# Rebalancing the depthwise-convolution taps between ScalarE and GpSimd, interleaving the two short attention units, and reordering the layernorm matmuls

A Trainium2 kernel in raw Bass, reviewed for correctness before it was run.

## The reference

~~~python
import math
import jax, jax.numpy as jnp
from jax import lax
import numpy as np
D_MODEL = 1024
BATCH = 1
SEQ = 512
DEPTH = 1
DEC_BATCH = 1
DEC_SEQ = 32
PAST_LEN = 1024
CHUNK = 64
N_META = 16
CONV_CH = 512
CONV_WIDTH = 31
SB_HEADS = 8
SB_HEAD_DIM = 64
SB_WIDTH = SB_HEADS * SB_HEAD_DIM
MIX_WIDTH = CONV_CH + SB_WIDTH
IN_WIDTH = 2 * CONV_CH + 3 * SB_WIDTH
Q_BLOCK = 128
N_GROUPS = 4
EXPERTS_PER_GROUP = 8
N_EXPERTS = N_GROUPS * EXPERTS_PER_GROUP
TOP_K = 2
D_EXPERT = 256
EPS = 1e-6
kernel_name = 'hymba_conformer_stickbreak_hmoe_stream'
def rmsnorm(x, g):
    xf = x.astype(jnp.float32)
    y = xf * lax.rsqrt(jnp.mean(xf * xf, axis=-1, keepdims=True) + EPS)
    return (y * g.astype(jnp.float32)).astype(x.dtype)
def layernorm(x, g, b):
    xf = x.astype(jnp.float32)
    mu = jnp.mean(xf, axis=-1, keepdims=True)
    var = jnp.mean(jnp.square(xf - mu), axis=-1, keepdims=True)
    y = (xf - mu) * lax.rsqrt(var + EPS)
    return (y * g.astype(jnp.float32) + b.astype(jnp.float32)).astype(x.dtype)
def causal_dwconv(u_hist, w, b):
    y = lax.conv_general_dilated(u_hist, w[:, None, :], window_strides=(1,), padding='VALID',
                                 dimension_numbers=('NWC', 'WIO', 'NWC'),
                                 feature_group_count=CONV_CH)
    return y + b
def sb_block(q, k, v, q_start):
    scale = 1.0 / math.sqrt(SB_HEAD_DIM)
    z = jnp.einsum('bqhd,bkhd->bhqk', q.astype(jnp.float32), k.astype(jnp.float32)) * scale
    t = q_start + jnp.arange(q.shape[1])
    s = jnp.arange(k.shape[1])
    vis = s[None, :] < t[:, None]
    log_keep = jnp.where(vis, jax.nn.log_sigmoid(-z), 0.0)
    later = lax.cumsum(log_keep, axis=3, reverse=True) - log_keep
    w = jnp.where(vis, jnp.exp(jax.nn.log_sigmoid(z) + later), 0.0)
    return jnp.einsum('bhqk,bkhd->bqhd', w, v.astype(jnp.float32))
def stick_breaking(q, k, v, q_start):
    tq = q.shape[1]
    outs = []
    for s0 in range(0, tq, Q_BLOCK):
        s1 = min(s0 + Q_BLOCK, tq)
        n_keys = q_start + s1
        outs.append(sb_block(q[:, s0:s1], k[:, :n_keys], v[:, :n_keys], q_start + s0))
    return jnp.concatenate(outs, axis=1)
def head_rmsnorm(o, g):
    y = o * lax.rsqrt(jnp.mean(o * o, axis=-1, keepdims=True) + EPS)
    b, t = o.shape[0], o.shape[1]
    return y.reshape(b, t, SB_WIDTH) * g.astype(jnp.float32)
def hier_moe(h, w_rg, b_rg, w_re, b_re, w_e_in, w_e_out):
    b, t, d = h.shape
    hf = h.reshape(b * t, d)
    lg = (hf @ w_rg).astype(jnp.float32) + b_rg.astype(jnp.float32)
    p_g = jax.nn.softmax(lg, axis=-1)
    g_sel = jnp.argmax(lg, axis=-1)
    p_g_sel = jnp.max(p_g, axis=-1, keepdims=True)
    le = ((hf @ w_re).astype(jnp.float32) + b_re.astype(jnp.float32)).reshape(-1, N_GROUPS, EXPERTS_PER_GROUP)
    le_sel = jnp.einsum('nge,ng->ne', le, jax.nn.one_hot(g_sel, N_GROUPS, dtype=jnp.float32))
    p_e = jax.nn.softmax(le_sel, axis=-1)
    top_p, top_i = lax.top_k(p_e, TOP_K)
    top_p = top_p / jnp.sum(top_p, axis=-1, keepdims=True)
    expert_id = g_sel[:, None] * EXPERTS_PER_GROUP + top_i
    gates = jnp.sum(jax.nn.one_hot(expert_id, N_EXPERTS, dtype=jnp.float32)
                    * (p_g_sel * top_p)[..., None], axis=1)
    out = jnp.zeros((b * t, d), jnp.float32)
    for e in range(N_EXPERTS):
        gu = hf @ w_e_in[e]
        act = jax.nn.silu(gu[:, :D_EXPERT]) * gu[:, D_EXPERT:]
        out = out + gates[:, e:e + 1] * (act @ w_e_out[e]).astype(jnp.float32)
    return out.astype(h.dtype).reshape(b, t, d)
def layer(x, conv_hist, k_past, v_past, p):
    (g_mix, w_in, conv_w, conv_b, ln_g, ln_b, g_sb, w_out,
     g_ffn, w_rg, b_rg, w_re, b_re, w_e_in, w_e_out) = p
    b, t, _ = x.shape
    h = rmsnorm(x, g_mix)
    proj = h @ w_in
    a_val, a_gate, q, k, v = jnp.split(
        proj, [CONV_CH, 2 * CONV_CH, 2 * CONV_CH + SB_WIDTH, 2 * CONV_CH + 2 * SB_WIDTH], axis=-1)
    u = a_val * jax.nn.sigmoid(a_gate)
    u_hist = jnp.concatenate([conv_hist, u], axis=1)
    a_out = jax.nn.silu(layernorm(causal_dwconv(u_hist, conv_w, conv_b), ln_g, ln_b))
    q = q.reshape(b, t, SB_HEADS, SB_HEAD_DIM)
    k = k.reshape(b, t, SB_HEADS, SB_HEAD_DIM)
    v = v.reshape(b, t, SB_HEADS, SB_HEAD_DIM)
    if k_past is None:
        k_all, v_all, q_start = k, v, 0
    else:
        k_all = jnp.concatenate([k_past, k], axis=1)
        v_all = jnp.concatenate([v_past, v], axis=1)
        q_start = k_past.shape[1]
    b_out = head_rmsnorm(stick_breaking(q, k_all, v_all, q_start), g_sb).astype(x.dtype)
    x = x + jnp.concatenate([a_out, b_out], axis=-1) @ w_out
    x = x + hier_moe(rmsnorm(x, g_ffn), w_rg, b_rg, w_re, b_re, w_e_in, w_e_out)
    return x, k, v, u_hist[:, -(CONV_WIDTH - 1):]
def setup_inputs(seed: int = 0) -> dict:
    key = jax.random.key(seed)
    ks = jax.random.split(key, 24)
    f32 = jnp.float32
    nrm = lambda k, shape, s: jax.random.normal(k, shape, f32) * s
    return {
        'x_prompt': nrm(ks[0], (BATCH, SEQ, D_MODEL), 1.0),
        'x_sample': nrm(ks[1], (DEC_BATCH, DEC_SEQ, D_MODEL), 1.0),
        'cache_k': nrm(ks[2], (DEPTH, DEC_BATCH, PAST_LEN, SB_HEADS, SB_HEAD_DIM), 1.0),
        'cache_v': nrm(ks[3], (DEPTH, DEC_BATCH, PAST_LEN, SB_HEADS, SB_HEAD_DIM), 1.0),
        'cache_conv': nrm(ks[4], (DEPTH, DEC_BATCH, CONV_WIDTH - 1, CONV_CH), 0.5),
        'meta_tokens': nrm(ks[5], (N_META, D_MODEL), 1.0),
        'g_mix': 1.0 + nrm(ks[6], (DEPTH, D_MODEL), 0.02),
        'w_in': nrm(ks[7], (DEPTH, D_MODEL, IN_WIDTH), D_MODEL ** -0.5),
        'conv_w': nrm(ks[8], (DEPTH, CONV_WIDTH, CONV_CH), CONV_WIDTH ** -0.5),
        'conv_b': nrm(ks[9], (DEPTH, CONV_CH), 0.02),
        'conv_ln_g': 1.0 + nrm(ks[10], (DEPTH, CONV_CH), 0.02),
        'conv_ln_b': nrm(ks[11], (DEPTH, CONV_CH), 0.02),
        'g_sb': 1.0 + nrm(ks[12], (DEPTH, SB_WIDTH), 0.02),
        'w_out': nrm(ks[13], (DEPTH, MIX_WIDTH, D_MODEL), MIX_WIDTH ** -0.5),
        'g_ffn': 1.0 + nrm(ks[14], (DEPTH, D_MODEL), 0.02),
        'w_router_group': nrm(ks[15], (DEPTH, D_MODEL, N_GROUPS), D_MODEL ** -0.5),
        'b_router_group': nrm(ks[16], (DEPTH, N_GROUPS), 0.01),
        'w_router_expert': nrm(ks[17], (DEPTH, D_MODEL, N_EXPERTS), D_MODEL ** -0.5),
        'b_router_expert': nrm(ks[18], (DEPTH, N_EXPERTS), 0.01),
        'w_expert_in': nrm(ks[19], (DEPTH, N_EXPERTS, D_MODEL, 2 * D_EXPERT), D_MODEL ** -0.5),
        'w_expert_out': nrm(ks[20], (DEPTH, N_EXPERTS, D_EXPERT, D_MODEL), D_EXPERT ** -0.5),
        'g_final': 1.0 + nrm(ks[21], (D_MODEL,), 0.02),
    }
def reference(x_prompt, x_sample, cache_k, cache_v, cache_conv, meta_tokens,
              g_mix, w_in, conv_w, conv_b, conv_ln_g, conv_ln_b, g_sb, w_out,
              g_ffn, w_router_group, b_router_group, w_router_expert, b_router_expert,
              w_expert_in, w_expert_out, g_final):
    meta = jnp.broadcast_to(meta_tokens[None].astype(x_prompt.dtype), (x_prompt.shape[0], N_META, D_MODEL))
    xp = jnp.concatenate([meta, x_prompt], axis=1)
    xs = x_sample
    kp_l, vp_l, cp_l, ks_l, vs_l, cs_l = [], [], [], [], [], []
    for l in range(DEPTH):
        p = (g_mix[l], w_in[l], conv_w[l], conv_b[l], conv_ln_g[l], conv_ln_b[l], g_sb[l], w_out[l],
             g_ffn[l], w_router_group[l], b_router_group[l], w_router_expert[l], b_router_expert[l],
             w_expert_in[l], w_expert_out[l])
        zero_hist = jnp.zeros((xp.shape[0], CONV_WIDTH - 1, CONV_CH), xp.dtype)
        xp, kp, vp, cp = layer(xp, zero_hist, None, None, p)
        xs, ksn, vsn, csn = layer(xs, cache_conv[l], cache_k[l], cache_v[l], p)
        kp_l.append(kp); vp_l.append(vp); cp_l.append(cp)
        ks_l.append(ksn); vs_l.append(vsn); cs_l.append(csn)
    y_prompt = rmsnorm(xp, g_final)[:, N_META:]
    y_sample = rmsnorm(xs, g_final)
    new_k_prompt = jnp.stack(kp_l)
    new_v_prompt = jnp.stack(vp_l)
    new_conv_prompt = jnp.stack(cp_l)
    new_k_sample = jnp.stack(ks_l)
    new_v_sample = jnp.stack(vs_l)
    new_conv_sample = jnp.stack(cs_l)
    return (y_prompt, y_sample, new_k_prompt, new_v_prompt, new_conv_prompt,
            new_k_sample, new_v_sample, new_conv_sample)
_drawn_inputs = setup_inputs
def setup_inputs(seed=0):
    import zlib
    import numpy as np
    out = dict(_drawn_inputs(seed))
    spreads = {}
    factors = {'conv_ln_b': 3.663,
     'g_ffn': 2.726,
     'b_router_group': 8.0,
     'b_router_expert': 4.091,
     'g_final': 2.749}
    for name, (base, spread) in spreads.items():
        noise = np.random.default_rng([zlib.crc32(name.encode()), seed]).standard_normal(out[name].shape)
        drawn = base * np.exp(spread * noise) if base else spread * noise
        out[name] = __import__('jax').numpy.asarray(drawn.astype(out[name].dtype))
    for name, factor in factors.items():
        out[name] = (out[name] * factor).astype(out[name].dtype)
    return out
~~~

## The kernel before

This version passed the check below.

Parts that the change does not touch are left out, as marked.

~~~python
from contextlib import ExitStack
import concourse.bass as bass
from concourse import mybir
ALU = mybir.AluOpType
ACT = mybir.ActivationFunctionType
AX = mybir.AxisListType
F32 = mybir.dt.float32
F32R = mybir.dt.float32r
BF16 = mybir.dt.bfloat16
I32 = mybir.dt.int32
U32 = mybir.dt.uint32
P = 128
D = 1024
KD = D // P
CC = 512
NI = CC // P
HEADS, HD = 8, 64
META, SEQ, TS, PAST = 16, 512, 32, 1024
TP = META + SEQ
S0 = TP + 16
COLS = S0 + TS
HALF = COLS // 2
DENSE = TP + TS
PROJ = DENSE // 2
ROWS = [P, P, P, P, COLS - 4 * P]
NC = len(ROWS)
TAPS = 31
HIST = TAPS - 1
UW = HIST + TP + HIST + TS
US = HIST + TP
EPS = 1e-6
NEG = -1.0e30
NG, EPG, NE, FE = 4, 8, 32, 256
TILE = 64
NTILE = COLS // TILE
BIGF = 65536.0
PAIRS = NE // 2
RING = 3
WI_SLOTS, WO_SLOTS, ROW_BUFS = 7, 7, 1
HALVED = 2
TAPS_EARLY = (10, 13, 13, 9, 9, 9, 9, 9, 13)
WV_PARTS = 4
ROUNDED_AT = {1: 1, 2: 2, 0: 3, 3: 4, 4: 5}
STEP_TAPS = 4
POOL_TAPS = (8, 8, 6)
PRODUCTS = (1, 1, 1, 1, 2, 1, 1, 2, 1, 1, 2, 1, 1, 1, 1, 2, 1, 1, 1, 1, 1, 1)
TURN_LAG, SUM_LAG = 2, 3
SQUARE_LAG, MEANS_LAG, NORM_LAG, OUT_LAG = 4, 4, 6, 7
WSLOTS = 6
WARM = 12
HSLOTS = 3
MORE_TURNED, MORE_XT, MORE_GU, MORE_SIL, MORE_ACT, MORE_ACT_TURNED, MORE_ACT_T, MORE_ROWS, MORE_SCALED = range(1, 10)
MORE = MORE_SCALED
def build(nc, x_prompt, x_sample, cache_k, cache_v, cache_conv, meta, g_mix, w_in, conv_w, conv_b,
          ln_g, ln_b, g_sb, w_out, g_ffn, w_rg, b_rg, w_re, b_re, w_ei, w_eo, g_fin,
          y_p, y_s, nk_p, nv_p, ncv_p, nk_s, nv_s, ncv_s):
    with ExitStack() as ctx:
        def sb(name, shape, dt=F32):
            return ctx.enter_context(nc.sbuf_tensor(name, shape, dt))
        def sem(name):
            return ctx.enter_context(nc.semaphore(name))
        ps = ctx.enter_context(nc.psum_tensor("ps", [P, 8, 512], F32))
        x = sb("x", [P, NC, D])
        def sb_rounded(name, cols):
            with nc.sbuf_tensor(name, [P, cols], F32R) as t:
# ... lines 66 to 80 left out
        negs = sb("negs", [P, 2 * P])
        nones = negs[:, P:2 * P]
        identb = sb("identb", [P, P], BF16)
        later = sb("later", [P, P], BF16)
        tril = sb("tril", [P, P], BF16)
        onesb = sb("onesb", [P, P], BF16)
        vt = sb("vt", [P, 24])
        cwt = sb("cwt", [P, NI, TAPS])
        stat = sb("stat", [P, 48])
        stat_o = sb("stat_o", [P, 4])[:, :]
        stat_h = sb("stat_h", [P, HEADS])[:, :]
        ln_stat = stat[:, 0:NC]
        carry = stat[:, 5:7]
        nhalf = sb("nhalf", [P, 1])
        bias36 = sb("bias36", [P, NG + NE])
        mixt = ht
        qt = qk[:, 0:NI, :]
        kt = qk[:, NI:2 * NI, :]
        h2t = [lowf[:, 4608 + 1024 * b:5632 + 1024 * b].rearrange("p (k t) -> p k t", k=KD) for b in range(2)]
        ckt = cw[:, 0:4096].rearrange("p (i s) -> p i s", i=NI)
        cv = cw[:, 4096:8192].rearrange("p (b c) -> p b c", b=8)
        wout = cw[:, :].rearrange("p (k n) -> p k n", k=8)
        def part(lo, n):
            return big[:, lo:lo + n]
        win = [part(s * 1024, 1024).rearrange("p (k n) -> p k n", k=KD) for s in range(WSLOTS)]
# ... lines 106 to 109 left out
        CW = UW - HIST
# ... lines 111 to 161 left out
        GU_BANK = (2, 3, 7)
# ... lines 163 to 214 left out
        h2_dram = nc.dram_tensor("h2_dram", (COLS, D), F32, kind="Internal").ap()
        tab_dram = nc.dram_tensor("tab_dram", (COLS * NE, 4), F32, kind="Internal").ap()
        y_dram = nc.dram_tensor("y_dram", (2 * COLS, D), F32, kind="Internal").ap()
# ... lines 218 to 330 left out
        y_cleared = sem("y_cleared")
        y_loaded = [sem(f"y_loaded{c}") for c in range(NC)]
        gfn_loaded = sem("gfn_loaded")
        sum_ready = sem("sum_ready")
        ssq3_ready = sem("ssq3_ready")
        yo_ready = sem("yo_ready")
        yo_stored = sem("yo_stored")
        N_CONST = 14
        EARLY_CONST = 9
        def many(qb):
            return [dict(qb=qb, i=i, n=P * qb + P, lo=512 - P * qb - P) for i in range(NI)]
        def few(unit, q0, p0, keys):
            sts = [dict(few=unit, q0=q0, p0=p0, own=True, n=32, lo=keys, src=kt, k0=q0)]
            for k0 in range(keys - 512, -1, -512):
                sts.append(dict(few=unit, q0=q0, p0=p0, own=False, n=512, lo=k0, src=ckt if unit == 0 else kt, k0=k0))
            return sts
        groups = [many(0), few(1, 512, 0, 512) + few(0, S0, 32, PAST), many(1), many(2), many(3)]
        CHUNK_OF = (0, 4, 1, 2, 3)
        order = groups[0] + [dict(ko=0)] + groups[1] + [dict(ko=1)] + groups[2] + [dict(ko=2)] + groups[3] + groups[4]
        NQ = len(order)
        steps = [st for st in order if "n" in st]
        NS = len(steps)
        for s, st in enumerate(steps):
            st["s"] = s
        for q, st in enumerate(order):
            st["q"], st["bank"] = q, 2 * ((NQ - 1 - q) % 2)
        for g, sts in enumerate(groups):
            for n, st in enumerate(sts):
                st.update(g=g, first=n == 0, last=n == len(sts) - 1)
        group_end = [sts[-1]["q"] for sts in groups]
        O_BANK = (6, 7, 6, 7, 6)
# ... lines 362 to 367 left out
        OUT_BANK = (4, 2, 6, 2, 6)
        MEAN_BANK, LN_BANK = 2, 0
# ... lines 370 to 383 left out
        LN_ROOT = NC + NC + 1
        block = ctx.enter_context(nc.Block())
        def by_partition(t, k):
            return t.rearrange("p (q k) -> p k q", k=k)
        def each_further_tile(eng, tile, before=lambda: None):
            eng.wait_ge(ent_ready, 1)
            most = eng.value_load(cnt[0:1, NE:NE + 1], min_val=0, max_val=COLS)
# ... lines 391 to 402 left out
        def _(sp):
# ... lines 404 to 422 left out
            sp.dma_start(x[32:64, 4, :], x_sample[0]).then_inc(x_loaded[4], 16)
            sp.dma_start(convrow[0:TAPS, :], conv_w[0]).then_inc(convw_loaded, 16)
            sp.dma_start(histrow[0:HIST, :], cache_conv[0, 0]).then_inc(hist_loaded, 16)
            starts = []
# ... lines 427 to 430 left out
            for j, lo in enumerate(starts):
# ... lines 432 to 434 left out
                if j >= 16 - 9:
                    r = j - (16 - 9)
                    sp.wait_ge(pool_chain, 1)
                    sp.dma_start(y_dram[P * r:P * r + P, :], zrows).then_inc(y_cleared, 16)
                if j == WSLOTS:
# ... lines 440 to 459 left out
            store_kos(0)
            sp.wait_ge(av_done, groups[1][-1]["s"] + 1)
            sp.dma_start(wout, w_out[0].rearrange("(k p) n -> p k n", p=P)).then_inc(wout_loaded, 16)
            store_kos(1)
            store_kos(2)
            def load_router():
                sp.wait_ge(av_done, NS)
                sp.dma_start(wrt[:, :, 0:NG], w_rg[0].rearrange("(p k) n -> p k n", p=P)).then_inc(router_loaded, 16)
                sp.dma_start(wrt[:, :, NG:], w_re[0].rearrange("(p k) n -> p k n", p=P)).then_inc(router_loaded, 16)
# ... lines 469 to 543 left out
            sp.dma_start(gfn, g_fin.rearrange("(a d) -> a d", a=1).broadcast_to([P, D])).then_inc(gfn_loaded, 16)
            def more(n, e, t):
                sp.wait_ge(more_free, n + 1)
                sp.dma_start(more_tab, tab_dram[bass.ds(t * (TILE * NE), TILE * NE), :].rearrange(
# ... lines 548 to 570 left out
        def _(pool):
            done = [0]
            def const(ins):
                done[0] += 1
                ins.then_inc(const_ready, 1)
            def settled():
                pool.wait_ge(const_ready, done[0])
# ... lines 578 to 597 left out
            def root(t):
                roots[0] += 1
                pool.wait_ge(var_ready, roots[0])
                pool.tensor_tensor(t, t, nhalf[0:t.shape[0], :].broadcast_to(list(t.shape)), ALU.pow).then_inc(rstd_ready, 1)
            for c in range(NC):
                root(stat[0:ROWS[c], 24 + c:25 + c])
            pool.wait_ge(v_done, NC)
            pool.memset(zrows, 0.0).then_inc(pool_chain, 1)
            def tap(n):
                i, j = taps[n]
                last = tap_before[n]
                if last < taps_by_dve:
                    pool.wait_ge(tap_done, last + 1)
                else:
                    pool.wait_ge(pool_tap_done, last - taps_by_dve + 1)
                t = product_of(n)
                pool.wait_ge(product_ready, n - taps_by_dve + 1)
                if j < TAPS - 1:
                    pool.tensor_tensor(conv[:, i, :], t, conv[:, i, :], ALU.add).then_inc(pool_tap_done, 1)
                    return
                pool.tensor_tensor(yc[:, i, 0:TP], t[:, 0:TP], conv[:, i, 0:TP], ALU.add).then_inc(yc_ready, 1)
                pool.tensor_tensor(yc[:, i, S0:COLS], t[:, US:US + TS], conv[:, i, US:US + TS], ALU.add).then_inc(pool_tap_done, 1)
            def head_root(g):
                t = stat_o if g == 1 else stat_h
                roots[0] += 1
                pool.wait_ge(var_ready, roots[0])
                pool.tensor_scalar(t, t, EPS, None, ALU.add).then_inc(head_mean_ready, 1)
                pool.wait_ge(head_mean_ready, g + 1)
                pool.tensor_tensor(t, t, nhalf[:, :].broadcast_to(list(t.shape)), ALU.pow).then_inc(rstd_ready, 1)
            marks = [taps_by_dve]
            for n in POOL_TAPS:
# ... lines 629 to 664 left out
            def gather(g):
# ... lines 666 to 668 left out
                pool.indirect_dma_start(
                    out=xg_of(g), out_offset=None, in_=h2_dram,
                    in_offset=bass.IndirectOffsetOnAxis(ap=rows_of[:, g, 0:1].bitcast(U32), axis=0),
                    bounds_check=COLS - 1, oob_is_err=False).then_inc(gathered_second if g == 1 else gathered[b], 16)
            def scatter(g):
                b = g % ROW_BUFS
# ... lines 675 to 679 left out
                pool.indirect_dma_start(
                    out=y_dram, out_offset=bass.IndirectOffsetOnAxis(ap=rows_of[:, g, 1:2].bitcast(U32), axis=0),
                    in_=yg[b], in_offset=None, bounds_check=2 * COLS - 1,
                    oob_is_err=False).then_inc(scattered[b], 16)
            gather(0)
            gather(1)
# ... lines 686 to 690 left out
            scatter(PAIRS - 2)
            def more(n, e, t):
                pool.wait_ge(more_loaded, n * 48 + 48)
                pool.sem_inc(pool_passed, 1)
# ... lines 695 to 698 left out
                pool.indirect_dma_start(
                    out=xg[0][0:TILE], out_offset=None, in_=h2_dram,
                    in_offset=bass.IndirectOffsetOnAxis(ap=more_in[0:TILE].bitcast(U32), axis=0),
                    bounds_check=COLS - 1, oob_is_err=False).then_inc(more_gathered, 16)
                pool.wait_ge(more_chain, n * MORE + MORE_SCALED)
                pool.sem_inc(pool_passed, 1)
                pool.indirect_dma_start(
                    out=y_dram, out_offset=bass.IndirectOffsetOnAxis(ap=more_out[0:TILE].bitcast(U32), axis=0),
                    in_=yg[0][0:TILE], in_offset=None, bounds_check=2 * COLS - 1,
                    oob_is_err=False).then_inc(more_scattered, 16)
                pool.wait_ge(more_scattered, n * 16 + 16)
                pool.sem_inc(more_free, 1)
            def table():
                for b in range(ROW_BUFS):
                    pool.wait_ge(scattered[b], 16 * len(range(b, PAIRS - 1, ROW_BUFS)))
                pool.memset(fill, BIGF).then_inc(pool_chain, 1)
                pool.wait_ge(pool_chain, 2)
                pool.dma_start(tab_dram.rearrange("(p r) f -> p (r f)", p=P), fill).then_inc(tab_filled, 16)
                pool.wait_ge(tab_filled, 16)
                for k in range(2):
                    for c in range(NC):
                        w = ROWS[c]
                        pool.indirect_dma_start(
                            out=tab_dram, out_offset=bass.IndirectOffsetOnAxis(ap=adr[k][0:w, c:c + 1].bitcast(U32), axis=0),
                            in_=ent[k][0:w, c, :], in_offset=None, bounds_check=COLS * NE - 1,
                            oob_is_err=False).then_inc(tab_stored, 16)
                pool.wait_ge(tab_stored, 16 * 2 * NC)
                pool.sem_inc(more_free, 1)
# ... lines 727 to 731 left out
        def _(pe):
# ... lines 733 to 794 left out
            values(NC - 1, None)
            def product(j, half, k, w, h, first, last):
                cols = slice(PROJ * half, PROJ * half + PROJ)
                return pe.matmul(ps[:, proj_bank(j) + half, 0:PROJ], w[:, k, :], h[:, k, cols], start=first, stop=last,
# ... lines 799 to 893 left out
            def weigh(st):
# ... lines 895 to 897 left out
                    if g < 2:
                        pe.wait_ge(ckt_ready[1], 2)
                    else:
                        pe.wait_ge(mixb_ready, g - 1)
                if "qb" in st:
                    for a in range(2):
                        h = 2 * st["i"] + a
                        for b in range(n // P):
                            mm = pe.matmul(ps[:, O_BANK[g], 64 * h:64 * h + 64], w[:, a, P * b:P * b + P],
                                           v[:, b, 64 * h:64 * h + 64], start=h == 0 and b == 0, stop=True, skip_group_check=True)
                    mm.then_inc(av_done, 1)
                    return
                if st["src"] is ckt and st["k0"] == 512:
                    pe.wait_ge(cv_loaded, 16)
                for b in range(max(1, n // P)):
                    r = slice(st["p0"], st["p0"] + n) if st["own"] else slice(0, P)
                    vals = v[r, 4, :] if st["own"] else (cv if st["src"] is ckt else v)[:, st["k0"] // P + b, :]
                    for a in range(2):
                        for i in range(NI):
                            h = 2 * i + a
                            o = P * st["few"] + 64 * a
                            mm = pe.matmul(ps[32 * i:32 * i + 32, O_BANK[g], o:o + 64], w[r, a, P * b + 32 * i:P * b + 32 * i + 32],
                                           vals[:, 64 * h:64 * h + 64], start=st["first"] and a == 0, stop=True, skip_group_check=True)
                mm.then_inc(av_done, 1)
            def turn_out(g):
                pe.wait_ge(onorm_ready, g + 1)
# ... lines 924 to 937 left out
            def mean():
# ... lines 939 to 943 left out
                mm.then_inc(mean_done, 1)
            def variance():
                pe.wait_ge(w_ready, NS)
                pe.wait_ge(sums_ready, 2)
# ... lines 948 to 951 left out
                mm.then_inc(var_done, 1)
            def spread():
                pe.wait_ge(rstd_ready, LN_ROOT)
                for c in range(NC):
# ... lines 956 to 965 left out
            LATE = (4, 5, 6, 7, 0, 1, 2, 3)
# ... lines 967 to 1004 left out
                    turn_ck(3)
                if step_at(q - TURN_LAG):
                    turn_weights(step_at(q - TURN_LAG))
                if step_at(q - SUM_LAG):
                    weigh(step_at(q - SUM_LAG))
                if group_at(q - OUT_LAG) is not None:
                    turn_out(group_at(q - OUT_LAG))
                if q == NQ:
                    mean()
            pe.wait_ge(wtt_ready, NS)
            pe.wait_ge(wout_loaded, 16)
            project(0, LATE[0:4])
            pe.wait_ge(dev_ready, NI)
            project(1, LATE[0:4])
            for g in range(len(groups)):
                if group_end[g] + OUT_LAG >= NQ + SUM_LAG:
                    turn_out(g)
            variance()
            pe.wait_ge(mixb_ready, NC)
            project(2, LATE[0:4])
            spread()
            def turn_h2(c):
                w = ROWS[c]
                pe.wait_ge(h2_ready, c + 1)
                if c >= 1:
                    pe.wait_ge(h2t_ready, c)
                else:
                    pe.wait_ge(co_ready, 2)
                pt = ps[:, 0:2, :].rearrange("p b (k t) -> p (b k) t", t=P)
                for k in range(KD):
                    mm = pe.transpose(pt[:, k, 0:w], h2[c % 2][0:w, P * k:P * k + P], ident[0:w, 0:w])
                    if c == NC - 1 and k == KD // 2 - 1:
                        mm.then_inc(h2_turned, 1)
# ... lines 1038 to 1180 left out
            for g in range(PAIRS - 1):
# ... lines 1182 to 1184 left out
                down(g)
            def more(n, e, t):
                pe.wait_ge(more_gathered, n * 16 + 16)
                pe.sem_inc(pe_passed, 1)
# ... lines 1189 to 1251 left out
        def _(act):
            def square_sum(out, src, acc):
                return act.activation(out, src, ACT.Square, accum_out=acc)
            def sumsq_input(c):
                w = ROWS[c]
                act.wait_ge(x_loaded[c], 32 if c in (0, 4) else 16)
                if c >= 1:
                    act.wait_ge(ssq_ready, c)
                square_sum(sq1[0:w, :], x[0:w, c, :], stat[0:w, c:c + 1]).then_inc(ssq_ready, 1)
            def copy_v(c):
                w = ROWS[c]
# ... lines 1263 to 1291 left out
            act.wait_ge(small_turned, 2)
            act.copy(cwt[:, :, :], ps[:, 7, 0:NI * TAPS].rearrange("p (i j) -> p i j", i=NI)).then_inc(small_ready, 1)
            act.wait_ge(small_turned, 3)
            act.copy(u[:, :, US:US + HIST], ps[:, 6, 0:NI * HIST].rearrange("p (i j) -> p i j", i=NI)).then_inc(small_ready, 1)
# ... lines 1296 to 1298 left out
            def copy_padded(dst, j, scale):
                b = proj_bank(j)
                for lo, n, src in ((0, PROJ, ps[:, b, 0:PROJ]), (PROJ, S0 - PROJ, ps[:, b + 1, 0:S0 - PROJ]),
                                   (S0, TS, ps[:, b + 1, TP - PROJ:PROJ])):
                    ins = act.activation(dst[:, lo:lo + n], src, ACT.Copy, scale=scale)
                ins.then_inc(qk_done, 1)
            for i in range(NI):
                act.wait_ge(proj_done, 2 * i + 1)
# ... lines 1307 to 1320 left out
            def copy_ck(n):
                b = 6 - 2 * n
                act.wait_ge(ck_turned, n + 1)
                for a in range(2):
                    ins = act.copy(ckt[:, :, P * b + P - P * a:P * b + 2 * P - P * a],
                                   ps[:, 4 + a, :].rearrange("p (i t) -> p i t", i=NI))
                ins.then_inc(ckt_ready[0], 1)
            def shares(st):
                s, n, bank = st["s"], st["n"], st["bank"]
# ... lines 1330 to 1333 left out
                if n < 384:
                    z = ps[:, bank:bank + 2, 0:n]
                    act.activation(t, z, ACT.Sigmoid).then_inc(beta_ready, 2)
                    act.activation(z, z, ACT.Sigmoid, scale=-1.0).then_inc(keep_ready, 2)
                    return
                for a in range(2):
                    z = ps[:, bank + a, 0:n]
                    act.activation(t[:, a], z, ACT.Sigmoid).then_inc(beta_ready, 1)
                    act.activation(z, z, ACT.Sigmoid, scale=-1.0).then_inc(keep_ready, 1)
            def copy_weights(st):
                s, n = st["s"], st["n"]
                act.wait_ge(w_turned, s + 1)
                if s >= 2:
                    act.wait_ge(av_done, s - 1)
                r = slice(st["p0"], st["p0"] + n) if n < P else slice(0, P)
                n = max(n, P)
# ... lines 1350 to 1356 left out
                act.wait_ge(ko_stored[0], 16 * 2)
                w = ROWS[4]
                act.copy(ko[2][0:w, 0, :], ps[0:w, bank, :]).then_inc(ko_ready, 1)
            def output_squares(g):
                act.wait_ge(av_done, groups[g][-1]["s"] + 1)
                if g >= 1:
                    act.wait_ge(onorm_ready, g)
                n = 256 if g == 1 else 512
                act.activation(osq[:, 0:n], ps[:, O_BANK[g], 0:n], ACT.Square, scale=HD ** -0.5).then_inc(osq_ready, 1)
            def deviation_square(i):
                act.wait_ge(dev_ready, i + 1)
                act.square(lnsq[:, i, :], yc[:, i, :]).then_inc(devsq_ready, 1)
            products = list(range(taps_by_dve, NI * TAPS))
            def product(n):
                i, j = taps[n]
                if n - taps_by_dve >= 4:
                    act.wait_ge(pool_tap_done, n - taps_by_dve - 3)
                act.activation(product_of(n), u[:, i, j:j + CW], ACT.Copy, scale=cwt[:, i, j:j + 1]).then_inc(product_ready, 1)
            for q in range(NQ + TURN_LAG):
                if group_at(q - SQUARE_LAG) is not None:
                    output_squares(group_at(q - SQUARE_LAG))
                if step_at(q):
                    shares(step_at(q))
                    if q in (0, 1):
                        copy_ck(2 * q)
                elif q < NQ and "ko" in order[q]:
                    copy_ko(order[q])
                for _ in range(PRODUCTS[q] if q < len(PRODUCTS) else 0):
                    product(products.pop(0))
                if step_at(q - TURN_LAG):
                    copy_weights(step_at(q - TURN_LAG))
            assert not products
            for i in range(NI):
                deviation_square(i)
            output_squares(NC - 1)
            act.wait_ge(ko_stored[1], 16 * 2)
            act.wait_ge(ko_stored[2], 16 * 2)
            act.wait_ge(norm_ready, 2)
            for i in range(NI):
                act.activation(mixt[:, i, :], yc[:, i, :], ACT.Silu, bias=vt[:, 16 + i:17 + i],
                               scale=vt[:, 12 + i:13 + i]).then_inc(mixa_ready, 1)
            def copy_h2t(c):
                w = ROWS[c]
                turned = ps[:, 0:2, :].rearrange("p b (k t) -> p (b k) t", t=P)
                act.wait_ge(h2_turned, c + 1)
# ... lines 1402 to 1409 left out
            def sumsq_x2(c):
# ... lines 1411 to 1414 left out
                if w == P:
                    square_sum(sq2[0:w, :], x[0:w, c, :], stat[0:w, 8 + c:9 + c]).then_inc(ssq2_ready, 1)
                    return
                square_sum(sq2[0:w, 0:512], x[0:w, c, 0:512], stat[0:w, 8 + c:9 + c]).then_inc(ssq2_ready, 1)
                act.wait_ge(x2_ready, NC + 1)
                square_sum(sq2[0:w, 512:1024], x[0:w, c, 512:1024], stat[0:w, 45:46]).then_inc(ssq2_ready, 1)
            act.preload_act_table_set("natural_log_exp_and_others")
            sumsq_x2(0)
# ... lines 1423 to 1451 left out
            for g in range(PAIRS - 1):
                silu(g)
                gated_rows(g)
            def more(n, e, t):
                act.wait_ge(more_chain, n * MORE + MORE_GU)
                act.activation(gact[0:TILE, :].rearrange("p (k q) -> p k q", k=2), by_partition(ps[0:TILE, GU_BANK[1], 0:FE], 2),
# ... lines 1458 to 1464 left out
            for c in range(NC):
                w = ROWS[c]
                act.wait_ge(sum_ready, c + 1)
                if c >= 1:
                    act.wait_ge(ssq3_ready, c)
                square_sum(sq3[0:w, :], x[0:w, c, :], stat[0:w, 16 + c:17 + c]).then_inc(ssq3_ready, 1)
        @block.vector
        def _(dve):
            chain = [0]
            rooted = [0]
            def halves(t):
                return t.rearrange("p (a t) -> p a t", a=2)
            def link(ins):
                chain[0] += 1
                ins.then_inc(dve_chain, 1)
                dve.wait_ge(dve_chain, chain[0])
            def rstd(dst, src, scale):
                dve.tensor_scalar(dst, src, scale, EPS, ALU.mult, ALU.add).then_inc(var_ready, 1)
                rooted[0] += 1
                dve.wait_ge(rstd_ready, rooted[0])
# ... lines 1485 to 1492 left out
            def copy_ht(c):
# ... lines 1494 to 1496 left out
                dve.tensor_tensor(ht[:, :, P * c:P * c + w], pt[:, :, 0:w],
                                  vt[:, 0:KD].unsqueeze(2).broadcast_to([P, KD, w]), ALU.mult).then_inc(ht_ready, 1)
            scale_input(0)
            dve.wait_ge(small_ready, 1)
            def high_part(c):
# ... lines 1502 to 1506 left out
                dve.tensor_copy(ht_hi[:, :, P * c:TP], ht[:, :, P * c:TP])
                dve.tensor_copy(ht_hi[:, :, TP:DENSE], ht[:, :, S0:COLS]).then_inc(ht_hi_ready, 1)
            def low_part(c):
                cols = slice(P * c, P * c + ROWS[c])
# ... lines 1511 to 1516 left out
                for lo, n, src in ((P * c, TP - P * c, P * c), (TP, 16, S0), (TP + 16, 16, S0 + 16)):
                    ins = dve.tensor_tensor(ht_lo[:, :, lo:lo + n], ht[:, :, src:src + n], ht_hi[:, :, lo:lo + n].bitcast(F32), ALU.subtract)
                    if lo < TP + 16:
                        link(ins)
                ins.then_inc(ht_lo_ready, 1)
            def lower_wv(q):
                dve.wait_ge(w_hi_ready, q + 1)
# ... lines 1524 to 1551 left out
            def tap():
# ... lines 1553 to 1556 left out
                else:
                    dve.wait_ge(tap_done, tap_before[n] + 1)
                    ins = dve.scalar_tensor_tensor(conv[:, i, :], u[:, i, j:j + CW], cwt[:, i, j:j + 1],
                                                   conv[:, i, :], ALU.mult, ALU.add)
                ins.then_inc(tap_done, 1)
                tapped[0] += 1
            for j in range(HSLOTS):
# ... lines 1564 to 1595 left out
            def variances():
                dve.wait_ge(var_done, 1)
                dve.tensor_scalar(ln_stat, ps[:, LN_BANK, 0:NC], -1.0 / CC, EPS, ALU.mult, ALU.add).then_inc(var_ready, 1)
            def normed():
                dve.wait_ge(spread_done, 1)
                dve.wait_ge(devsq_ready, NI)
                for lo, n, bank in ((0, 512, LN_BANK), (512, COLS - 512, LN_BANK + 1)):
                    dve.tensor_tensor(yc[:, :, lo:lo + n], ps[:, bank, 0:n].unsqueeze(1).broadcast_to([P, NI, n]),
                                      yc[:, :, lo:lo + n], ALU.mult).then_inc(norm_ready, 1)
            def weights(st):
                s, n, bank = st["s"], st["n"], st["bank"]
                cached = "few" in st and not st["own"]
                w = wts[s % 4]
                def scan(a):
                    dve.wait_ge(keep_ready, 2 * s + a + 1)
                    k = ps[:, bank + a, 0:n][:, ::-1]
                    dve.tensor_tensor_scan(k, k, nones[:, 0:1].broadcast_to([P, n]), carry[:, a:a + 1] if cached else 1.0,
                                           ALU.mult, ALU.max).then_inc(left_ready, 1)
                def taken(heads):
                    dve.wait_ge(left_ready, 2 * s + heads.stop)
                    dve.wait_ge(beta_ready, 2 * s + heads.stop)
                    return dve.tensor_tensor(w[:, heads, 0:n - 1], ps[:, bank + heads.start:bank + heads.stop, 1:n],
                                             w[:, heads, 0:n - 1], ALU.mult)
                if "qb" in st and n >= 384:
                    for a in range(2):
                        scan(a)
                        ins = taken(slice(a, a + 1))
                    ins.then_inc(w_ready, 1)
                    return
                if cached:
                    dve.wait_ge(dve_chain, carried[0])
                for a in range(2):
                    scan(a)
                if cached:
                    dve.wait_ge(beta_ready, 2 * s + 2)
                    dve.tensor_tensor(w[:, :, n - 1:n], w[:, :, n - 1:n], carry.unsqueeze(2), ALU.mult).then_inc(dve_chain, 1)
                    chain[0] += 1
                if "few" in st and not st["last"] and st["k0"] + n != PAST + n:
                    dve.wait_ge(left_ready, 2 * s + 2)
                    if cached:
                        dve.wait_ge(dve_chain, chain[0])
                    dve.tensor_copy(carry.unsqueeze(2), ps[:, bank:bank + 2, 0:1]).then_inc(dve_chain, 1)
                    chain[0] += 1
                    carried[0] = chain[0]
                taken(slice(0, 2)).then_inc(w_ready, 1)
            def head_means(g):
                t, n = (stat_o, 256) if g == 1 else (stat_h, 512)
                dve.wait_ge(osq_ready, g + 1)
                dve.tensor_reduce(t, osq[:, 0:n].rearrange("p (h d) -> p h d", d=HD), AX.X, ALU.add).then_inc(var_ready, 1)
            def heads_normed(g):
                dve.wait_ge(rstd_ready, NC + g + 1)
                if g == 0:
                    dve.wait_ge(y_cleared, 16 * 9)
                elif g >= 2:
                    dve.wait_ge(o_turned, g - 1)
                t, o, n = (stat_o, ot, 4) if g == 1 else (stat_h, osb[g % 2], HEADS)
                dve.tensor_tensor(o.rearrange("p (h d) -> p h d", d=HD), ps[:, O_BANK[g], 0:n * HD].rearrange("p (h d) -> p h d", d=HD),
                                  t.unsqueeze(2).broadcast_to([P, n, HD]), ALU.mult).then_inc(onorm_ready, 1)
            def outputs_in(g):
                dve.wait_ge(o_turned, g + 1)
# ... lines 1656 to 1661 left out
                else:
                    c = CHUNK_OF[g]
                    ins = dve.tensor_tensor(mixt[:, NI:2 * NI, P * c:P * c + P],
                                            ps[:, O_BANK[g], :].rearrange("p (i t) -> p i t", i=NI),
                                            vt[:, 20:24].unsqueeze(2).broadcast_to([P, NI, P]), ALU.mult)
                ins.then_inc(mixb_ready, 1)
            def copy_co(b):
                dve.wait_ge(co_turned, b + 1)
                dve.tensor_copy(co[b][0:HIST, :], ps[0:HIST, b, :]).then_inc(co_ready, 1)
            def copy_ck(n):
                b = 6 - 2 * n
                dve.wait_ge(ck_turned, n + 1)
                for a in range(2):
                    ins = dve.tensor_copy(ckt[:, :, P * b + P - P * a:P * b + 2 * P - P * a],
                                          ps[:, 6 + a, :].rearrange("p (i t) -> p i t", i=NI))
                ins.then_inc(ckt_ready[1], 1)
            def ended(q):
                if group_at(q - MEANS_LAG) is not None:
                    head_means(group_at(q - MEANS_LAG))
                if group_at(q - OUT_LAG) is not None:
                    outputs_in(group_at(q - OUT_LAG))
            carried = [0]
            for q in range(NQ):
                if group_at(q - NORM_LAG) is not None:
                    heads_normed(group_at(q - NORM_LAG))
                if q == NQ - 1:
                    dve.wait_ge(yc_ready, NI)
                    dve.wait_ge(pool_tap_done, NI * TAPS - taps_by_dve)
                    summed(ysum, yc)
                if step_at(q):
                    weights(step_at(q))
                    if q in (0, 1):
                        copy_ck(2 * q + 1)
                ended(q)
# ... lines 1696 to 1726 left out
            def normed_h2(c):
# ... lines 1728 to 1738 left out
                if w == P:
                    dve.tensor_scalar(stat[0:w, 32 + c:33 + c], stat[0:w, 8 + c:9 + c], 1.0 / D, EPS, ALU.mult, ALU.add).then_inc(var_ready, 1)
                else:
                    link(dve.tensor_scalar(stat[0:w, 8 + c:9 + c], stat[0:w, 8 + c:9 + c], 1.0 / D, EPS, ALU.mult, ALU.add))
# ... lines 1743 to 1747 left out
                dve.wait_ge(rstd_ready, rooted[0])
                dve.tensor_scalar(h, h, stat[0:w, 32 + c:33 + c], None, ALU.mult).then_inc(h2_ready, 1)
            def choose(c):
                w = ROWS[c]
# ... lines 1752 to 1767 left out
            def place_at(c):
# ... lines 1769 to 1777 left out
                else:
                    t = tmp[0:w, 0:2 * NE].rearrange("p (k e) -> p k e", k=2)
                    link(dve.tensor_tensor(t, pos.unsqueeze(1).broadcast_to([w, 2, NE]), pick[c][0:w], ALU.mult))
                    ins = dve.tensor_reduce(at[0:w, c, :], t, AX.X, ALU.add)
                ins.then_inc(at_ready, 1)
                dve.wait_ge(at_ready, c + 1)
            def places(c):
                w = ROWS[c]
                dve.tensor_tensor(place[c][0:w], iotile[0:w].unsqueeze(1).broadcast_to([w, 2, TILE]),
                                  at[0:w, c, :].unsqueeze(2).broadcast_to([w, 2, TILE]), ALU.is_equal).then_inc(places_ready, 1)
            def entries(c):
                w = ROWS[c]
                dve.tensor_tensor(entry[c][0:w], pick[c][0:w].unsqueeze(2).broadcast_to([w, 2, 2, NE]),
                                  low2[0:w, c].unsqueeze(3).broadcast_to([w, 2, 2, NE]), ALU.mult).then_inc(entries_ready, 1)
            dve.wait_ge(router_loaded, 16 * 5)
            residual(0)
# ... lines 1794 to 1829 left out
            dve.tensor_tensor(e2, m2, m1, ALU.subtract).then_inc(gsub_ready, 1)
            dve.tensor_tensor(c3(ex), lg[:, :, NG:NG + NE], m1.unsqueeze(2).broadcast_to([P, NC, NE]), ALU.subtract).then_inc(gsub_ready, 1)
            dve.wait_ge(tab_summed, 1)
            sums2 = ps[:, 6, 0:2 * PAIRS].rearrange("p (f g) -> p g f", f=2)
            dve.tensor_scalar(rows_of, sums2, BIGF, None, ALU.add).then_inc(tab_ready, 1)
            link(dve.tensor_scalar(last_rows, sums2[:, PAIRS - 1, 0:1], BIGF, None, ALU.add))
            dve.wait_ge(gexp_ready, 2)
# ... lines 1837 to 1869 left out
            def gates_in():
                dve.wait_ge(gates_summed, 1)
                dve.tensor_copy(tab[:, :, 2:3], ps[:, 7, 0:PAIRS].unsqueeze(2)).then_inc(tab_ready, 1)
            def copy_xt(g):
                dve.wait_ge(xg_turned, g + 1)
# ... lines 1875 to 1953 left out
_INS = ['x_prompt', 'x_sample', 'cache_k', 'cache_v', 'cache_conv', 'meta_tokens', 'g_mix', 'w_in',
        'conv_w', 'conv_b', 'conv_ln_g', 'conv_ln_b', 'g_sb', 'w_out', 'g_ffn', 'w_router_group',
        'b_router_group', 'w_router_expert', 'b_router_expert', 'w_expert_in', 'w_expert_out', 'g_final']
_OUTS = [(1, SEQ, D), (1, TS, D), (1, 1, TP, HEADS, HD), (1, 1, TP, HEADS, HD), (1, 1, HIST, CC),
         (1, 1, TS, HEADS, HD), (1, 1, TS, HEADS, HD), (1, 1, HIST, CC)]
def kernel(**inputs):
# ... lines 1960 to 1965 left out
    for name in _INS:
        a = _np.ascontiguousarray(inputs[name])
        arrays[f"in_{name}"] = a
        args.append(nc.dram_tensor(f"in_{name}", a.shape, _mybir.dt.from_np(a.dtype), kind="ExternalInput").ap())
    for i, shape in enumerate(_OUTS):
        args.append(nc.dram_tensor(f"out_{i}", shape, _mybir.dt.float32, kind="ExternalOutput").ap())
# ... lines 1972 to 1975 left out
~~~

## The change

The change shortens the attention phase. GpSimd now computes every second of its convolution products itself, so ScalarE makes 13 instead of 26. The steps of the new-token unit and the cached unit alternate, each with its own carry, so that one unit's scan need not wait on the other's carry. On TensorE the layernorm variance and spread matmuls move earlier around the output projection, and the Silu table is loaded ahead of its use.

~~~diff
--- before.py
+++ after.py
@@ -41,10 +41,10 @@
 TAPS_EARLY = (10, 13, 13, 9, 9, 9, 9, 9, 13)
 WV_PARTS = 4
 ROUNDED_AT = {1: 1, 2: 2, 0: 3, 3: 4, 4: 5}
 STEP_TAPS = 4
-POOL_TAPS = (8, 8, 6)
-PRODUCTS = (1, 1, 1, 1, 2, 1, 1, 2, 1, 1, 2, 1, 1, 1, 1, 2, 1, 1, 1, 1, 1, 1)
+POOL_TAPS = (10, 7, 6)
+PRODUCTS = (1, 1, 1, 1, 1, 0, 1, 0, 1, 0, 1, 1, 0, 1, 0, 1, 1, 0, 1)
 TURN_LAG, SUM_LAG = 2, 3
 SQUARE_LAG, MEANS_LAG, NORM_LAG, OUT_LAG = 4, 4, 6, 7
 WSLOTS = 6
 WARM = 12
@@ -89,9 +89,9 @@
         stat = sb("stat", [P, 48])
         stat_o = sb("stat_o", [P, 4])[:, :]
         stat_h = sb("stat_h", [P, HEADS])[:, :]
         ln_stat = stat[:, 0:NC]
-        carry = stat[:, 5:7]
+        carries = [stat[:, 5:7], stat[:, 13:15]]
         nhalf = sb("nhalf", [P, 1])
         bias36 = sb("bias36", [P, NG + NE])
         mixt = ht
         qt = qk[:, 0:NI, :]
@@ -339,13 +339,14 @@
         EARLY_CONST = 9
         def many(qb):
             return [dict(qb=qb, i=i, n=P * qb + P, lo=512 - P * qb - P) for i in range(NI)]
         def few(unit, q0, p0, keys):
-            sts = [dict(few=unit, q0=q0, p0=p0, own=True, n=32, lo=keys, src=kt, k0=q0)]
+            sts = [dict(few=unit, q0=q0, p0=p0, own=True, n=32, src=kt, k0=q0, more=True)]
             for k0 in range(keys - 512, -1, -512):
-                sts.append(dict(few=unit, q0=q0, p0=p0, own=False, n=512, lo=k0, src=ckt if unit == 0 else kt, k0=k0))
+                sts.append(dict(few=unit, q0=q0, p0=p0, own=False, n=512, src=ckt if unit == 0 else kt, k0=k0, more=k0 > 0))
             return sts
-        groups = [many(0), few(1, 512, 0, 512) + few(0, S0, 32, PAST), many(1), many(2), many(3)]
+        new, kept = few(1, 512, 0, 512), few(0, S0, 32, PAST)
+        groups = [many(0), [new[0], kept[0], new[1], kept[1], kept[2]], many(1), many(2), many(3)]
         CHUNK_OF = (0, 4, 1, 2, 3)
         order = groups[0] + [dict(ko=0)] + groups[1] + [dict(ko=1)] + groups[2] + [dict(ko=2)] + groups[3] + groups[4]
         NQ = len(order)
         steps = [st for st in order if "n" in st]
@@ -609,10 +610,16 @@
                 if last < taps_by_dve:
                     pool.wait_ge(tap_done, last + 1)
                 else:
                     pool.wait_ge(pool_tap_done, last - taps_by_dve + 1)
-                t = product_of(n)
-                pool.wait_ge(product_ready, n - taps_by_dve + 1)
+                t, m = product_of(n), n - taps_by_dve
+                if m % 2:
+                    if m >= 4:
+                        pool.wait_ge(pool_tap_done, m - 3)
+                    pool.tensor_scalar(t, u[:, i, j:j + CW], cwt[:, i, j:j + 1], None, ALU.mult).then_inc(pool_chain, 1)
+                    pool.wait_ge(pool_chain, 1 + m // 2 + 1)
+                else:
+                    pool.wait_ge(product_ready, m // 2 + 1)
                 if j < TAPS - 1:
                     pool.tensor_tensor(conv[:, i, :], t, conv[:, i, :], ALU.add).then_inc(pool_tap_done, 1)
                     return
                 pool.tensor_tensor(yc[:, i, 0:TP], t[:, 0:TP], conv[:, i, 0:TP], ALU.add).then_inc(yc_ready, 1)
@@ -906,8 +913,10 @@
                             mm = pe.matmul(ps[:, O_BANK[g], 64 * h:64 * h + 64], w[:, a, P * b:P * b + P],
                                            v[:, b, 64 * h:64 * h + 64], start=h == 0 and b == 0, stop=True, skip_group_check=True)
                     mm.then_inc(av_done, 1)
                     return
+                if st is kept[0]:
+                    pe.wait_ge(av_done, s)
                 if st["src"] is ckt and st["k0"] == 512:
                     pe.wait_ge(cv_loaded, 16)
                 for b in range(max(1, n // P)):
                     r = slice(st["p0"], st["p0"] + n) if st["own"] else slice(0, P)
@@ -1013,17 +1022,17 @@
                     mean()
             pe.wait_ge(wtt_ready, NS)
             pe.wait_ge(wout_loaded, 16)
             project(0, LATE[0:4])
+            variance()
             pe.wait_ge(dev_ready, NI)
             project(1, LATE[0:4])
             for g in range(len(groups)):
                 if group_end[g] + OUT_LAG >= NQ + SUM_LAG:
                     turn_out(g)
-            variance()
+            spread()
             pe.wait_ge(mixb_ready, NC)
             project(2, LATE[0:4])
-            spread()
             def turn_h2(c):
                 w = ROWS[c]
                 pe.wait_ge(h2_ready, c + 1)
                 if c >= 1:
@@ -1365,9 +1374,9 @@
                 act.activation(osq[:, 0:n], ps[:, O_BANK[g], 0:n], ACT.Square, scale=HD ** -0.5).then_inc(osq_ready, 1)
             def deviation_square(i):
                 act.wait_ge(dev_ready, i + 1)
                 act.square(lnsq[:, i, :], yc[:, i, :]).then_inc(devsq_ready, 1)
-            products = list(range(taps_by_dve, NI * TAPS))
+            products = list(range(taps_by_dve, NI * TAPS, 2))
             def product(n):
                 i, j = taps[n]
                 if n - taps_by_dve >= 4:
                     act.wait_ge(pool_tap_done, n - taps_by_dve - 3)
@@ -1385,8 +1394,9 @@
                     product(products.pop(0))
                 if step_at(q - TURN_LAG):
                     copy_weights(step_at(q - TURN_LAG))
             assert not products
+            act.preload_act_table_set("silu_and_others")
             for i in range(NI):
                 deviation_square(i)
             output_squares(NC - 1)
             act.wait_ge(ko_stored[1], 16 * 2)
@@ -1604,9 +1614,9 @@
                                       yc[:, :, lo:lo + n], ALU.mult).then_inc(norm_ready, 1)
             def weights(st):
                 s, n, bank = st["s"], st["n"], st["bank"]
                 cached = "few" in st and not st["own"]
-                w = wts[s % 4]
+                w, carry = wts[s % 4], carries[st.get("few", 0)]
                 def scan(a):
                     dve.wait_ge(keep_ready, 2 * s + a + 1)
                     k = ps[:, bank + a, 0:n][:, ::-1]
                     dve.tensor_tensor_scan(k, k, nones[:, 0:1].broadcast_to([P, n]), carry[:, a:a + 1] if cached else 1.0,
@@ -1622,22 +1632,25 @@
                         ins = taken(slice(a, a + 1))
                     ins.then_inc(w_ready, 1)
                     return
                 if cached:
-                    dve.wait_ge(dve_chain, carried[0])
-                for a in range(2):
-                    scan(a)
-                if cached:
-                    dve.wait_ge(beta_ready, 2 * s + 2)
-                    dve.tensor_tensor(w[:, :, n - 1:n], w[:, :, n - 1:n], carry.unsqueeze(2), ALU.mult).then_inc(dve_chain, 1)
+                    dve.wait_ge(dve_chain, carried[st["few"]])
+                    for a in range(2):
+                        dve.wait_ge(beta_ready, 2 * s + a + 1)
+                        ins = dve.tensor_tensor(w[:, a, n - 1:n], w[:, a, n - 1:n], carry[:, a:a + 1], ALU.mult)
+                        scan(a)
+                    ins.then_inc(dve_chain, 1)
                     chain[0] += 1
-                if "few" in st and not st["last"] and st["k0"] + n != PAST + n:
+                else:
+                    for a in range(2):
+                        scan(a)
+                if st.get("more"):
                     dve.wait_ge(left_ready, 2 * s + 2)
                     if cached:
                         dve.wait_ge(dve_chain, chain[0])
                     dve.tensor_copy(carry.unsqueeze(2), ps[:, bank:bank + 2, 0:1]).then_inc(dve_chain, 1)
                     chain[0] += 1
-                    carried[0] = chain[0]
+                    carried[st["few"]] = chain[0]
                 taken(slice(0, 2)).then_inc(w_ready, 1)
             def head_means(g):
                 t, n = (stat_o, 256) if g == 1 else (stat_h, 512)
                 dve.wait_ge(osq_ready, g + 1)
@@ -1679,9 +1692,9 @@
                 if group_at(q - MEANS_LAG) is not None:
                     head_means(group_at(q - MEANS_LAG))
                 if group_at(q - OUT_LAG) is not None:
                     outputs_in(group_at(q - OUT_LAG))
-            carried = [0]
+            carried = [0, 0]
             for q in range(NQ):
                 if group_at(q - NORM_LAG) is not None:
                     heads_normed(group_at(q - NORM_LAG))
                 if q == NQ - 1:
~~~

## The check

The check is the build for the chip, then a run in the instruction-level simulator with its race detector on. The run must end, and the outputs must be finite and agree with the reference within bounds. The ways it can end:

A. it passes
B. a data race: two accesses to the same memory (SBUF, PSUM or DRAM) that nothing orders, a PSUM bank conflict among them
C. a semaphore race: a wait that different increments can meet, or an increment or clear that is not ordered with a wait and can change what the wait sees
D. deadlock or hang: instructions wait on each other for ever, whether the build finds the cycle, the simulator stops, or the run times out
E. NaN or inf turns up in an output or on the way
F. wrong values: finite, but they differ from the reference by more than the check allows
G. a read of memory that was never written or still holds another tile's data, or an access out of bounds
H. the build refuses the kernel: no space, an operand or instruction that the hardware rules do not allow, or a check of the builder such as low-precision accumulation
I. the chip stops the program with an error

## The review, before the run

**Product counts.** `TAPS_EARLY` sums to 94, and `STEP_TAPS` adds 4. The old `PRODUCTS` summed to 26, so `taps_by_dve` is 98 and Pool has m = 0..25. ScalarE's `range(taps_by_dve, NI * TAPS, 2)` has 13 entries and the new `PRODUCTS` sums to 13, so `assert not products` holds. Even m waits `product_ready` m//2+1, which reaches 13.

**Pool products.** `pool_chain` is 1 after the `zrows` memset. The product at m=1 makes it 2, and m=25 makes it 14. `1 + m // 2 + 1` gives exactly those values, so each add waits for its own product.
- Buffer reuse: the wait `m - 3` means tap m-4 is done, which matches ScalarE's four-buffer rule. ScalarE keeps the even buffers and Pool the odd ones.
- Pool's new reads of `u` and `cwt` follow its m=0 wait on a ScalarE product. They also follow `tap_done` for the same channel block.
- The first writes of buffers 1 and 3 inherit order from ScalarE's product 0. The memory behind `product_of` is not shown.

**Tap and root cycle.** The marks become 10, 17, 23 and 26 taps. ScalarE's product m=14 at q=10 needs tap 10, behind `head_root(0)`, which needs DVE's q=7. Product m=22 at q=16 needs tap 18, behind `head_root(1)`, which needs DVE's q=13. Neither closes a cycle.

**Stale count in `table()`.** It still has `pool.memset(fill, BIGF).then_inc(pool_chain, 1)`, then `pool.wait_ge(pool_chain, 2)`, then a DMA that reads `fill`. The semaphore already stands at 14, so the wait no longer covers the memset. The DMA could read `fill` too early, which is a real data race.

`table()` appears to be the `before` of `each_further_tile`, run only when the largest expert count in `cnt[0:1, NE:NE+1]` exceeds `TILE` = 64. With 560 tokens, top 2 and 32 experts, the mean is 35. The scaled router biases are small beside logits of spread near 2.7, so a maximum near 50 to 55 is expected. The simulator's race detector sees only what executes. This line deserves the least trust.

**Carries.** `stat[:, 13:15]` lies between columns 8..12 and 16..20, so no visible user overlaps it.
- `carried[few]` is recorded at each copy and waited on before the next cached step of that unit.
- In kept[1], the copy over the carry waits for both scans (`left_ready`) and for the second multiply (`dve_chain`). The first multiply precedes it on the same engine.
- `beta_ready` 2s+a+1 matches one increment per head at n=512.
- `more` is true for both own steps and for k0=512, which is exactly where a successor exists.

**PSUM of group 1.** new[0] is still first and sets `start` once per quadrant of bank 7. The cached unit's columns 0..127 find clear bits and overwrite; later steps add. new[0] uses rows 0:32 and kept[0] rows 32:64. The PSUM page of the Trainium skill says different row tiles writing one bank and quadrant collide. `pe.wait_ge(av_done, s)` serialises them. kept[2] stays last, so the guard on the `wout` load still holds.

**Layernorm order.** `variance()` writes bank 0 after `w_ready` NS and `sums_ready` 2. `project(0)` uses banks 4–5 and `project(1)` banks 2–3. `spread()` writes banks 0–1 after `LN_ROOT`, so DVE has already read the variance.

The new order would deadlock only if DVE sums the squares after `outputs_in(4)`. ScalarE makes all squares before `output_squares(NC - 1)`, so the sum naturally comes first; that part of DVE's tail is not shown.

**Build.** `lo` leaves the short steps, and no visible line reads it there. `silu_and_others` must be a known set name. A Pool `tensor_scalar` with a [P,1] operand looks ordinary.

**Numerics.** The arithmetic is the same, with products moved between engines.

A 0.76, B 0.12, C 0.01, D 0.04, E 0.01, F 0.02, G 0.01, H 0.03, I 0.00

Forecast: A

## The result

The version passed the check. It also gave the right result on a Trainium2 chip.

## An earlier try

An earlier version of this change failed with a data race:

~~~text
PsumBankConflict: PSUM bank conflict (core 0): PE WRITE(ps) and the earlier PE WRITE(ps) both use PSUM bank 7, partitions 0-31, and nothing orders them: the earlier instruction is PE instruction #1058 and engine PE is only synchronized with PE instructions through #1053. PSUM collision: two Tensor Engine matmuls from different row tiles (stationary operands at SBUF partitions 0 and 32, tiling mode 32x32) write the same PSUM bank quadrant (partitions 0-31 and 0-31) without ordering. The PE array runs different row tiles of one tiling mode concurrently; on trn2 this is NRT error 1004 (PSUM_COLLISION) at 4 or more fp32 columns per matmul and silently wrong sums at 1-2 columns. Order the two with a semaphore wait, or put them on different banks. (neuron-cc's scheduler fences such pairs, in a pass concourse does not run; Tile serializes the accesses to each PSUM bank.)
Prior Instruction I-2040 :  PE Matmult out=[dt.float32@ps_set+3776:[[4096, 32], [1, 64]]] in=[dt.float32@low_set+11328:[[14256, 32], [1, 64]], dt.float32@big_set+7680:[[24576, 32], [1, 32]]] start_tensor_calc=False stop_tensor_calc=True tile_size=(32, 32) tile_position=(0, 0) 
[cut]
~~~

From that version to this one:

~~~diff
--- before.py
+++ after.py
@@ -908,18 +908,20 @@
                         pe.wait_ge(mixb_ready, g - 1)
                 if "qb" in st:
                     for a in range(2):
                         h = 2 * st["i"] + a
                         for b in range(n // P):
                             mm = pe.matmul(ps[:, O_BANK[g], 64 * h:64 * h + 64], w[:, a, P * b:P * b + P],
                                            v[:, b, 64 * h:64 * h + 64], start=h == 0 and b == 0, stop=True, skip_group_check=True)
                     mm.then_inc(av_done, 1)
                     return
+                if st is kept[0]:
+                    pe.wait_ge(av_done, s)
                 if st["src"] is ckt and st["k0"] == 512:
                     pe.wait_ge(cv_loaded, 16)
                 for b in range(max(1, n // P)):
                     r = slice(st["p0"], st["p0"] + n) if st["own"] else slice(0, P)
                     vals = v[r, 4, :] if st["own"] else (cv if st["src"] is ckt else v)[:, st["k0"] // P + b, :]
                     for a in range(2):
                         for i in range(NI):
                             h = 2 * i + a
                             o = P * st["few"] + 64 * a
~~~

## Which parts matter

Each of these was run through the same check:

- the change without its part at lines 910 to 1017 (from `if st["src"] is ckt and st["k0"] == 512:`) of the kernel before: failed with a data race ("PsumBankConflict: PSUM bank conflict (core 0): PE WRITE(ps) and the earlier PE WRITE(ps) both use PSUM bank 7, partitions 0-31, and nothing orders them: the earlier instruction is PE instruction #1058 and engine PE is only synchronized with PE instructions through #1053. PSUM collision: two Tensor Engine matmuls from different row tiles (stationary operands at SBUF partitions 0 and 32, tiling mode 32x32) write the same PSUM bank quadrant (partitions 0-31 and 0-31) without ordering. The PE array runs different row tiles of one tiling mode concurrently; on")
- the change without its part at lines 1626 to 1683 (from `dve.wait_ge(dve_chain, carried[0])`) of the kernel before: passed the check

## Why

**The bank-7 order decides the result.** Interleaving puts `kept[0]` directly after `new[0]`. Both are `own` steps: `new[0]` reads stationary rows 0:32 (`p0=0`) and `kept[0]` rows 32:64 (`p0=32`). Both write `O_BANK[1]`, which is bank 7, in the quadrants `32 * i:32 * i + 32`, at different columns. The columns do not help, because the collision is per bank and quadrant.

The added line is `if st is kept[0]: pe.wait_ge(av_done, s)`. Each `weigh` call increments `av_done` once, on its last matmul. Group 0 holds steps 0 to 3, `new[0]` is step 4 and `kept[0]` is step 5. If `s` is that step number (its binding is among the left-out lines), a wait for 5 means that `new[0]` has finished.

The earlier try differs from this version only by that wait, and it failed with a `PsumBankConflict` on "PSUM bank 7, partitions 0-31". Its prior output `ps_set+3776` is 192 columns into bank 7, which is `P * st["few"] + 64 * a` with `few` 1 and `a` 1. So the earlier write is `new[0]`, for `i` 0. The run without the part at lines 910 to 1017 gave the same message; that range seems also to drop the early `variance()`.

In the old order `new[1]` stood between the two, so `kept[0]` was step 6 and ScalarE's `act.wait_ge(av_done, s - 1)` before it copied that step's weights already covered `new[0]`. The other cached steps use `slice(0, P)`, so they are not 32-row tiles of the same mode.

**Accumulation.** `start=st["first"] and a == 0` is true only in `new[0]`, once per quadrant. The cached unit's columns 0 to 127 then have clear bits, so their first write overwrites. A `start` in `kept[0]` would have cleared the bits of `new[0]`, and `new[1]` would then have overwritten its sums (not run).

**Carries.** With alternating units, one shared carry would be overwritten by `kept[0]` before `new[1]` read it (not run). `carries[st.get("few", 0)]` keeps them apart.

The run without lines 1626 to 1683 passed, so the multiply-before-scan order, `st.get("more")` and the two-entry `carried` are not needed to pass this check. The old single `carried[0]` holds the latest copy's count, which covers the earlier ones. The old condition merely adds one copy after `new[1]`, into a carry that nobody reads again.

**Tap products.** ScalarE makes 13 even products. The new `PRODUCTS` sums to 13, and Pool's largest `product_ready` wait is 24 // 2 + 1 = 13. Pool's odd products raise `pool_chain` from 1 to 14, and `1 + m // 2 + 1` runs from 2 to 14. Without that wait no semaphore would order the add's read of `t` after the product's write (not run). The waits on tap m - 4 fit four product buffers used in turn; `product_of` is among the left-out lines.

**Layernorm matmuls.** `spread()` still follows `variance()` and waits for `rstd_ready` at `LN_ROOT`, so DVE has read the variance from bank 0 before it is overwritten. No run isolates this move.

**Not settled.** `table()` still says `pool.wait_ge(pool_chain, 2)` after `pool.memset(fill, BIGF)`. By the visible increments the semaphore already stands at 14, so the wait holds nothing back; 15 would be the matching value. The pass suggests that that path did not run. It appears to be the preparation for experts with more than one tile of tokens, but its call is left out.

## On a chip

The version also gave the right result on a Trainium2 chip, so the path that its inputs took came out right there. If the runs did not enter `table()`, both leave open whether its DMA can read `fill` before the memset lands: this rests on the code's stale count and on the Trainium skill's GPSIMD page, by which an instruction's completion gates what waits on its semaphore and does not hold back the next Pool instruction.

## The review in hindsight

The forecast of a pass was right. The deciding step was in the PSUM paragraph: "new[0] uses rows 0:32 and kept[0] rows 32:64", followed by "`pe.wait_ge(av_done, s)` serialises them." The earlier try confirms that this wait is what separates a pass from a bank conflict in exactly that bank.

The carry analysis was sound as far as it went. It did not say that the old conditions would also have worked with the new order, as the run without that part shows.

The stale `pool_chain` count was found and worked out correctly. Its weight rested on "a maximum near 50 to 55 is expected", an estimate of the expert load that no shown run measured. The pass agrees with the path not being taken.

## What to carry to other kernels

When matmul steps are reordered, list for each pair of matmuls that nothing orders, adjacent or not, the stationary operand's row tile, the PSUM bank and the output quadrants: different row tiles of one tiling mode on one bank and quadrant need an order between them, such as a semaphore wait, even on the same engine and at disjoint columns. When two accumulations are interleaved, check that each has its own carry and that `start` is still set on the first matmul issued in each bank and quadrant and on no later one while those sums are open. When a change adds increments to an existing semaphore, recount every constant wait on it, rarely taken paths included, since a passing run may never reach them.
